# A change to a kernel

A Trainium2 kernel in raw Bass. Each change is traced through the code before it is run; then its result is given, and at the end why.

## The inputs

From the reference program:

~~~python
D_MODEL = 1024
BATCH = 1
SEQ = 1024
DEPTH = 1
DEC_BATCH = 8
DEC_SEQ = 8
PAST_LEN = 256
PAGE_SIZE = 128
HEAD_DIM = 64
N_HEADS = D_MODEL // HEAD_DIM
H_A = (3 * N_HEADS) // 8
G_B = N_HEADS // 4
H_C = N_HEADS - H_A - G_B
W_A = H_A * HEAD_DIM
W_B = G_B * HEAD_DIM
W_C = H_C * HEAD_DIM
MIX_WIDTH = W_A + W_B + W_C
GDN_CONV = 4
GDN_CHUNK = 64
CHUNK = 128
FOX_QBLOCK = 128
D_FF = 2816
FFN_CONV = 3
N_IN = 4 * W_A + 2 * H_A + 2 * W_B + 3 * W_C + H_C
EPS = 1e-6
NEG_INF = -1e30
kernel_name = 'hymba_gdn_gmlp_fox_convffn_step'
~~~

The reference program's inputs, by name, type and shape:

~~~text
x_prompt: float32 [1, 1024, 1024]
x_sample: float32 [8, 8, 1024]
state_gdn_conv: float32 [1, 8, 3, 1152]
state_gdn_S: float32 [1, 8, 6, 64, 64]
cache_fox_k: float32 [1, 20, 128, 6, 64]
cache_fox_v: float32 [1, 20, 128, 6, 64]
cache_fox_logf: float32 [1, 20, 128, 6]
state_ffn_conv: float32 [1, 8, 2, 5632]
page_table: int32 [8, 2]
c_prompt: float32 [1, 1024]
c_sample: float32 [8, 1024]
w_ada: float32 [1, 1024, 6144]
b_ada: float32 [1, 6144]
g_pre_mix: float32 [1, 1024]
g_post_mix: float32 [1, 1024]
g_pre_ffn: float32 [1, 1024]
g_post_ffn: float32 [1, 1024]
w_in: float32 [1, 1024, 3218]
w_out: float32 [1, 1024, 1024]
gdn_conv_w: float32 [1, 4, 1152]
gdn_A_log: float32 [1, 6]
gdn_dt_bias: float32 [1, 6]
gdn_norm_g: float32 [1, 64]
chunk_ln_g: float32 [1, 256]
chunk_ln_b: float32 [1, 256]
chunk_w_s: float32 [1, 4, 128, 128]
chunk_b_s: float32 [1, 4, 128]
fox_f_bias: float32 [1, 6]
w_up: float32 [1, 1024, 5632]
ffn_conv_w: float32 [1, 3, 5632]
w_down: float32 [1, 2816, 1024]
~~~

## The kernel

This version passes the check below. Parts that the changes do not touch are left out, as marked.

~~~python
from contextlib import ExitStack
import concourse.bass as bass
import numpy as np
from concourse import mybir
F32 = mybir.dt.float32
BF16 = mybir.dt.bfloat16
F32R = mybir.dt.float32r
I32 = mybir.dt.int32
ACT = mybir.ActivationFunctionType
ALU = mybir.AluOpType
AX = mybir.AxisListType
P = 128
D = 1024
KD = D // P
SEQ = 1024
NT = SEQ // P
NBATCH = 8
SSEQ = 8
NSAMP = NBATCH * SSEQ
TOK = SEQ + NSAMP
HD = 64
H_A, G_B, H_C = 6, 4, 6
W_A, W_B, W_C = H_A * HD, G_B * HD, H_C * HD
PAIRS = H_A // 2
PAGE = 128
# ... lines 26 to 122 left out
class Chain:
    def __init__(self, eng, sem, base=0):
        self.eng, self.sem, self.base, self.n = eng, sem, base, 0
    def link(self, ins, K=None):
        self.n += 1
        ins.then_inc(self.sem, 1)
        if K:
            wait_apart(self.eng, K, (self.sem, self.base + self.n))
        else:
            self.eng.wait_ge(self.sem, self.base + self.n)
def wait_apart(eng, K, *waits):
    waits = [(sem, n if isinstance(n, int) else eng.snap(eng.to_reg(n))) for sem, n in waits]
    eng.wait_ge(K.cst_in, 32)
    for sem, n in waits:
        eng.wait_ge(sem, n)
def after(eng, sem, n):
    if not (isinstance(n, int) and n <= 0):
        eng.wait_ge(sem, n)
def stage_semaphores(nc, own):
# ... lines 142 to 146 left out
    def sem(name, ahead=0):
        taken.append(nc.alloc_semaphore(name=name))
        if ahead:
            nc.sync.sem_inc(taken[-1], ahead)
        return taken[-1]
# ... lines 152 to 174 left out
def token_projection(nc, ctx, K):
    with ExitStack() as own:
        sem = stage_semaphores(nc, own)
        sb = lambda n, s, d=F32: own.enter_context(nc.sbuf_tensor(n, s, d))
# ... lines 179 to 206 left out
        st = sb("tp_st", [P, 6])
# ... lines 208 to 224 left out
        whi_set, wlo_d, wlo_p, sumsq, ms_set, r_set, xn_set, x_turned, h_set, h_chain, hi_set, lo_set, z_mm, z_out = (
            sem("tp_" + n) for n in ("whi_set wlo_d wlo_p sumsq ms_set r_set xn_set x_turned h_set h_chain hi_set lo_set "
# ... lines 227 to 232 left out
        def weights(s):
            return (wA, wB, wA)[s][:, :, :, 0:TM_PARTS[s][1]]
        @block.sync
        def _(sp):
# ... lines 237 to 239 left out
            def wa_load(g):
                if g not in TURNED:
                    after(sp, comb_out, g - 1)
                    sp.dma_start(br[:, g % 2], K.b_ada[g:g + 1].broadcast_to([NSEQ, 512])).then_inc(br_in[g % 2], 16)
# ... lines 244 to 270 left out
            for dst, src in ((gn[:], K.gn_d.broadcast_to([P, HD])), (lng[:], K.lng_d.broadcast_to([P, W_B])),
                             (lnb[:], K.lnb_d.broadcast_to([P, W_B])), (wsT[:], K.wsT_d), (wsT8[:], K.wsT8_d),
                             (bs[:], K.bs_d)):
                sp.dma_start(dst, src).then_inc(small_in, 16)
# ... lines 275 to 320 left out
        def _(pool):
# ... lines 322 to 324 left out
            def norm(t):
# ... lines 326 to 329 left out
                pool.tensor_tensor(ss[0:n, t % 2, 2:3], ss[0:n, t % 2, 1:2], mhalf[0:n], ALU.pow).then_inc(r_set, 1)
            def tril():
                pool.wait_ge(small_in, 96)
                pool.wait_ge(K.cst_in, 32)
                pool.tensor_tensor(wsT[:], wsT[:], K.tri.unsqueeze(1).broadcast_to([P, G_B, P]), ALU.mult).then_inc(ws_set, 1)
                pool.tensor_tensor(wsT8[:], wsT8[:], K.tri8.unsqueeze(1).broadcast_to([NSAMP, G_B, NSAMP]), ALU.mult)\
                    .then_inc(ws_set, 1)
            def lo(t):
                pool.wait_ge(hi_set, t + 1)
                pool.tensor_tensor(K.h_lo[:, :, cols(t)], hs[:, :, 0:ROWS[t]], K.h_hi[:, :, cols(t)], ALU.subtract).then_inc(lo_set, 1)
# ... lines 340 to 345 left out
            def split(r):
                s, i = r // 4, r % 4
                n = TM_PARTS[s][1]
                pool.wait_ge(whi_set, r + 1)
                pool.tensor_tensor(weights(s)[:, 1, 2 * i:2 * i + 2], raw[:, r % 2, :, 0:n], weights(s)[:, 0, 2 * i:2 * i + 2],
                                   ALU.subtract).then_inc(wlo_p, 1)
# ... lines 352 to 445 left out
        def _(act):
# ... lines 447 to 449 left out
            def norm(t):
# ... lines 451 to 453 left out
                act.wait_ge(r_set, t + 1)
# ... lines 455 to 459 left out
            def split(r):
                s, i = r // 4, r % 4
                n = TM_PARTS[s][1]
                act.wait_ge(raw_in[r % 2], 16 * (r // 2 + 1))
                if s == 2:
                    act.wait_ge(z_mm, NTT)
                act.activation(weights(s)[:, 0, 2 * i:2 * i + 2], raw[:, r % 2, :, 0:n], ACT.Copy).then_inc(whi_set, 1)
            def hi(t):
                act.wait_ge(h_set, t + 1)
                act.activation(K.h_hi[:, :, cols(t)], hs[:, :, 0:ROWS[t]], ACT.Copy).then_inc(hi_set, 1)
# ... lines 470 to 505 left out
        def _(dve):
            ln = Chain(dve, ln_chain)
            oc = Chain(dve, ob_chain)
            def take(g):
                dve.wait_ge(comb_mm, g + 1)
                if g in TURNED:
                    dve.tensor_tensor(modT[:, 4 * g:4 * g + 4, :], psC[:, 0:4 * NSEQ].rearrange("p (c n) -> p c n", c=4),
                                      bT[:, 4 * g:4 * g + 4].unsqueeze(2).broadcast_to([P, 4, NSEQ]), ALU.add).then_inc(comb_out, 1)
# ... lines 514 to 518 left out
            def split(r):
                s, i = r // 4, r % 4
                n = TM_PARTS[s][1]
                dve.wait_ge(whi_set, r + 1)
                dve.tensor_tensor(weights(s)[:, 1, 2 * i:2 * i + 2], raw[:, r % 2, :, 0:n], weights(s)[:, 0, 2 * i:2 * i + 2],
                                  ALU.subtract).then_inc(wlo_d, 1)
            def gains(n):
# ... lines 526 to 528 left out
                dve.scalar_tensor_tensor(K.gain[:, n], modT[:, scale * KD:(scale + 1) * KD, :], 1.0,
                                         K.gpre[:, n, :].unsqueeze(2).broadcast_to([P, KD, NSEQ]), ALU.add, ALU.mult).then_inc(g_done, 1)
                dve.tensor_copy(K.shift[:, n], modT[:, shift * KD:(shift + 1) * KD, :]).then_inc(g_done, 1)
                dve.wait_ge(g_done, 2 * n + 2)
            def h(t):
# ... lines 534 to 538 left out
                else:
                    chain = Chain(dve, h_chain)
                    for n, (o, a, b, op) in enumerate(made):
                        ins = dve.tensor_tensor(o, a, b, op)
# ... lines 543 to 545 left out
            def moments(t):
# ... lines 547 to 549 left out
                dve.bn_aggr(mv[0:n, 0:2], st[0:n]).then_inc(ln_var, 1)
# ... lines 551 to 568 left out
            def gate(t):
# ... lines 570 to 572 left out
                dve.tensor_tensor(g, g, gn[0:n].unsqueeze(1).broadcast_to([n, H_A, HD]), ALU.mult).then_inc(gate_set, 1)
# ... lines 574 to 598 left out
def feature_projection(nc, ctx, K):
    with ExitStack() as own:
        sem = stage_semaphores(nc, own)
        sb = lambda n, s, d=F32: own.enter_context(nc.sbuf_tensor(n, s, d))
# ... lines 603 to 631 left out
        sq_set, n_mm, r_set = sem("fp_sq_set"), sem("fp_n_mm"), sem("fp_r_set")
# ... lines 633 to 641 left out
        def _(sp):
            sp.dma_start(wf[:, 1], K.w_fm_d[1]).then_inc(w_in[1], 16)
            for dst, src in ((prev[:], K.gprev_d), (cw[:], K.gconv_d), (bias[:], K.bias_d), (reset[32:32 + H_A], K.reset_d[0:H_A]),
                             (reset[64:64 + H_A], K.reset_d[H_A:])):
                sp.dma_start(dst, src).then_inc(small_in, 16)
            sp.dma_start(K.vx[:, 0:NT], K.scr_v[0:SEQ].rearrange("(t p) n -> p t n", p=P)).then_inc(v_in, 16)
            sp.dma_start(K.vx[0:NSAMP, NT], K.scr_v[SEQ:TOK]).then_inc(v_in, 16)
            for i in range(FT):
# ... lines 650 to 653 left out
                if i == 1:
                    sp.wait_ge(row_dve, 10)
                    sp.dma_start(K.rows[R_LNB:R_LNB + H_A], logf[0:H_A]).then_inc(row_in, 16)
                    sp.dma_start(K.logf_out, logf[64:64 + H_C]).then_inc(k_out, 16)
                    sp.dma_start(K.scr_nd, K.rows[64:64 + H_C, 0:SEQ]).then_inc(k_out, 16)
                a = i - 3
                if 0 <= a < FT_A:
# ... lines 661 to 664 left out
                    if a < NQK:
                        sp.wait_ge(r_set, 3 * a + 3)
# ... lines 667 to 681 left out
        def _(pe):
            def norm(a, p):
# ... lines 684 to 687 left out
                else:
                    pe.wait_ge(r_set, 3 * a + 1)
# ... lines 690 to 696 left out
            for i in range(FT):
# ... lines 698 to 701 left out
                for kk in range(KD):
# ... lines 703 to 709 left out
                    if 0 <= t <= NT and kk == 1:
                        if t == 0:
                            pe.wait_ge(row_dve, 10)
                            pe.wait_ge(row_in, 32)
                            pe.wait_ge(r_set, 3 * NQK)
# ... lines 715 to 740 left out
            def split(i):
                pool.wait_ge(w_hi_set, i + 1)
                after(pool, fm_mm, i - 1)
                pool.tensor_tensor(w_lo[:, i % 2], K.w_fm_raw if i == 0 else wf[:, i % 2], w_hi[:, i % 2], ALU.subtract)\
                    .then_inc(w_lo_set, 1)
# ... lines 746 to 758 left out
        def _(act):
            act.wait_ge(zero_set, 3)
            def split(i):
                if i == 0:
                    act.wait_ge(K.w_fm_in, 16)
                else:
                    act.wait_ge(w_in[i % 2], 16 * (i // 2 + i % 2))
                after(act, fm_mm, i - 1)
                act.activation(w_hi[:, i % 2], K.w_fm_raw if i == 0 else wf[:, i % 2], ACT.Copy).then_inc(w_hi_set, 1)
            def thirds(dst, bank):
                return ((dst[:, 0:2 * THIRD].rearrange("p (a n) -> p a n", a=2), bank[:, 0:2, 0:THIRD]),
                        (dst[:, 2 * THIRD:SEQ], bank[:, 2, 0:REST]))
# ... lines 771 to 790 left out
            chain = Chain(act, row_act)
# ... lines 792 to 798 left out
            chain.link(act.activation(x[:, SEQ:TOK], sample, ACT.Identity, bias=bias[:, 0:1]))
            act.sem_inc(fm_out, 1)
            chain.link(act.activation(e, x, ACT.Abs))
            chain.link(act.activation(e, e, ACT.Exp, scale=-1.0))
            act.activation(nexpA[32:64], bias[32:64, 1:2], ACT.Exp)
            chain.link(act.activation(e, e, ACT.Ln, bias=1.0))
# ... lines 805 to 829 left out
        def _(dve):
            dve.wait_ge(small_in, 80)
            def conv(i):
                k = i % 2
                chain = Chain(dve, conv_chain, i * 6)
# ... lines 835 to 839 left out
                for tap in range(TAPS_A):
# ... lines 841 to 848 left out
                    if tap < TAPS_A - 1:
                        one.then_inc(conv_chain, 1)
                        chain.n += 1
                        chain.link(two)
                two.then_inc(conv_set, 1)
            def norm(a):
                after(dve, r_out, 16 * a)
                for p, (c, w) in enumerate(PIECES):
                    dve.wait_ge(n_mm, 3 * a + p + 1)
                    dve.tensor_scalar(rb[:, c:c + w], N_BANK[p][0:2, 0:w], EPS, float(HD) if a < PAIRS else 1.0, ALU.add, ALU.mult)\
                        .then_inc(r_set, 1)
            chain = Chain(dve, row_dve)
            x, e = rowx[:], rowe[:]
            r = slice(32, 32 + H_A)
            f = slice(64, 64 + H_C)
            dve.wait_ge(row_act, 4)
            dve.memset(K.rows[96:128, :], 0.0)
            chain.link(dve.scalar_tensor_tensor(K.rows[32:64, :], x[32:64], 0.0, e[32:64], ALU.max, ALU.add))
            chain.link(dve.scalar_tensor_tensor(logf[64:96], x[64:96], 0.0, e[64:96], ALU.min, ALU.subtract))
            chain.link(dve.scalar_tensor_tensor(logf[0:32], x[0:32], 0.0, e[0:32], ALU.min, ALU.subtract))
            chain.link(dve.tensor_scalar(K.rows[32:64, :], K.rows[32:64, :], nexpA[32:64], -1.0, ALU.mult, ALU.mult))
            chain.link(dve.tensor_scalar(K.rows[64:96, :], logf[64:96], -1.0, None, ALU.mult))
            chain.link(dve.tensor_copy(x[32:32 + H_A], K.rows[r, :]))
            chain.link(dve.tensor_copy(x[64:64 + H_C], K.rows[f, :]))
            chain.link(dve.tensor_tensor_scan(K.rows[r, :], reset[r], x[r], 0.0, ALU.mult, ALU.add))
            chain.link(dve.tensor_tensor_scan(K.rows[f, :], reset[f], x[f], 0.0, ALU.mult, ALU.add))
            g = K.rows[r, 0:SEQ].rearrange("p (t n) -> p t n", n=P)
            dve.tensor_tensor(K.rows[96:96 + H_A, 0:SEQ].rearrange("p (t n) -> p t n", n=P),
                              g[:, :, P - 1:P].broadcast_to([H_A, NT, P]), g, ALU.subtract)
            g = K.rows[r, SEQ:TOK].rearrange("p (t n) -> p t n", n=SSEQ)
            chain.link(dve.tensor_tensor(K.rows[96:96 + H_A, SEQ:TOK].rearrange("p (t n) -> p t n", n=SSEQ),
                                         g[:, :, SSEQ - 1:SSEQ].broadcast_to([H_A, NBATCH, SSEQ]), g, ALU.subtract))
# ... lines 881 to 888 left out
def forgetting_attention(nc, ctx, K):
    with ExitStack() as own:
        sem = stage_semaphores(nc, own)
        sb = lambda n, s, d=F32: own.enter_context(nc.sbuf_tensor(n, s, d))
        UNITS = PAIRS * NT
        QC = 2 * P
        nb = sb("fa_nb", [P, 2, 2, SEQ])
# ... lines 896 to 908 stand in the diff
        table = sb("ca_table", [1, NBATCH * NPAGE], I32)
        kp = sb("ca_k", [P, 2, PAIRS, PAST])
        vp = sb("ca_v", [P, 2, NPAGE, W_C])
        vo = sb("ca_vo", [SSEQ, 2, W_C])
        dn = sb("ca_dn", [R, 2, KEYS])
        qb = sb("ca_q", [P, 2, PAIRS, R])
# ... lines 915 to 918 left out
        own48 = sb("ca_own48", [R, NBATCH, SSEQ])
        (table_in, ca_clear, ca_q, own_mm, own_set, ca_dn, ca_s, ca_max, ca_p, ca_dg, ca_t, ca_pt, ca_v, ca_hi, ca_lo) = (
            sem("ca_" + n) for n in "table_in clear q own_mm own_set dn s max p dg t pt v hi lo".split())
        page_in = [sem("ca_page_in0"), sem("ca_page_in1")]
        LOADS = 16 * (3 * NPAGE + 1)
        FIRST = 2
# ... lines 925 to 935 stand in the diff
        done_dve = [sum(on_dve[:n + 1]) for n in range(len(groups))]
        block = own.enter_context(nc.Block())
        def transposed(eng, n):
            if on_dve[n]:
                eng.wait_ge(pt_dve, done_dve[n])
            else:
                eng.wait_ge(pt_act, done_act[n])
        def spread(eng, n):
# ... lines 944 to 966 stand in the diff
        def _(sp):
            def decays(j):
                for hh in range(2):
                    after(sp, max_set, 2 * NT * (j - 1))
                    sp.dma_start(nb[:, j % 2, hh], K.scr_nd[2 * j + hh:2 * j + hh + 1].broadcast_to([P, SEQ])).then_inc(nb_in[j % 2], 16)
            def pages(b):
                k, t = b % 2, SEQ + b * SSEQ
                after(sp, ca_v, b - 1)
                for pg in range(NPAGE):
                    v = sp.value_load(table[0:1, b * NPAGE + pg:b * NPAGE + pg + 1], min_val=0, max_val=NPOOL - 1)
                    rows = slice(pg * PAGE, (pg + 1) * PAGE)
                    sp.dma_start(kp[:, k, :, rows], K.ckT[bass.ds(v, 1)].rearrange("a p j n -> (a p) j n")).then_inc(page_in[k], 16)
                    sp.dma_start(vp[:, k, pg, :], K.cv[bass.ds(v, 1)].rearrange("a p n -> (a p) n")).then_inc(page_in[k], 16)
                    src = K.clf[bass.ds(v, 1)].rearrange("a p n -> (a p) n").unsqueeze(1).broadcast_to([H_C, SSEQ, PAGE])
                    sp.dma_start(dn[:, k, rows], src).then_inc(page_in[k], 16)
# ... lines 982 to 984 left out
            sp.wait_ge(table_in, 16)
            pages(0)
            decays(1)
            for b in range(1, NBATCH):
                pages(b)
                if b == 3:
# ... lines 991 to 996 stand in the diff
                t = SEQ + b * SSEQ
                after(pool, ca_s, b - 1)
# ... lines 999 to 1004 stand in the diff
                j, i = u // NT, u % NT
                n = (i + 1) * P
                after(pe, max_set, 2 * u)
                for c in range(0, n, 512):
                    w = min(512, n - c)
                    for hh in range(2):
                        r = rows_of[hh]
                        pe.matmul(psS[hh][:, c:c + w], K.qkc[r, j, i * P:(i + 1) * P], K.qkc[r, PAIRS + j, c:c + w],
                                  start=True, stop=(c + w < n))
                for hh in range(2):
# ... lines 1015 to 1036 stand in the diff
                        last = pe.matmul(psO[hh][rows_of[hh], c:QC], K.vx[:, b, (2 * j + hh) * HD:(2 * j + hh + 1) * HD], pt[:, hh, q % 2, b, c:QC],
                                         start=(b == 0), stop=(b == 2 * m + 1))
                        if b == 2 * m + 1:
                            last.then_inc(pv_mm, 1)
            def scores_c(b):
                pe.wait_ge(page_in[b % 2], LOADS * (b // 2 + 1))
                pe.wait_ge(ca_q, H_C * (b + 1))
                if b == 0:
                    pe.wait_ge(own_set, 1)
                ps = psO[1][0:R]
# ... lines 1047 to 1051 left out
            def turn_c(b):
# ... lines 1053 to 1056 left out
                pe.matmul(psO[1][0:SSEQ, NPAGE * R:(NPAGE + 1) * R], pc[:, PAST:KEYS], dgc[:], start=True, stop=True).then_inc(ca_t, 1)
# ... lines 1058 to 1069 left out
                last.then_inc(ca_v, 1)
            pe.wait_ge(c16_set, 1)
            pe.matmul(psO[1][0:R, 0:NSAMP], K.cst[64:64 + H_C, C_ROW48:C_ROW48 + R], K.rows[64:64 + H_C, SEQ:TOK], start=True, stop=True)\
                .then_inc(own_mm, 1)
            for u in range(UNITS + 2):
                if u < UNITS:
                    scores(u)
                if 1 <= u <= UNITS:
                    turn(u - 1)
                if u >= 3 and u % 2 == 1:
                    values((u - 3) // 2)
                b, step = divmod(u - FIRST, 3)
                if 0 <= b < NBATCH:
                    (scores_c, turn_c, values_c)[step](b)
        @block.scalar
        def _(act):
            def exp(u, hh):
# ... lines 1087 to 1093 stand in the diff
            def spread_c(b):
                act.wait_ge(ca_t, b + 1)
                after(act, ca_v, b)
                for ps, rows in free:
                    act.activation(ptc[rows, 0:NPAGE], ps[rows, 0:NPAGE * R].rearrange("p (c r) -> p c r", c=NPAGE), ACT.Copy)\
                        .then_inc(ca_pt, 1)
                act.activation(ptc[0:SSEQ, NPAGE], psO[1][0:SSEQ, NPAGE * R:(NPAGE + 1) * R], ACT.Copy).then_inc(ca_pt, 1)
            for u in range(UNITS + 2):
                before = mine(u - 1, False) if 0 < u <= UNITS else []
                half = len(before) // 2
                for hh in range(2):
                    if u < UNITS:
                        exp(u, hh)
                    for n in (before[:half], before[half:])[hh]:
# ... lines 1108 to 1119 stand in the diff
                    .then_inc(ca_hi, 1)
        @block.vector
        def _(dve):
            dve.tensor_copy(c16[:], K.cst[:, C_ID:C_ID + 2 * P]).then_inc(c16_set, 1)
            chain = Chain(dve, at_chain)
            def maximum(u, hh):
# ... lines 1126 to 1129 left out
                dve.wait_ge(s_mm, 2 * u + hh + 1)
                if u >= 2:
                    dve.wait_ge(t_mm, group_of[u - 2, hh, i_last(u - 2)] + 1)
                chain.link(dve.tensor_tensor_reduce(pb[:, u % 2, hh, 0:n], psS[hh][:, 0:n], nb[:, j % 2, hh, 0:n], 1.0, -3e38,
                                                    ALU.add, ALU.max, st[:, u % 2, hh, 0:1]))
                dve.tensor_scalar(st[:, u % 2, hh, 1:2], st[:, u % 2, hh, 0:1], -1.0, None, ALU.mult).then_inc(max_set, 1)
            def i_last(u):
# ... lines 1137 to 1144 stand in the diff
                dve.tensor_scalar(dn[:, b % 2, PAST:KEYS], own48[:, b], dn[:, b % 2, PAST - 1:PAST], None, ALU.add).then_inc(ca_dn, 1)
            def maximum_c(b):
                dve.wait_ge(ca_dn, b + 1)
                dve.wait_ge(ca_s, b + 1)
                after(dve, ca_t, b)
                chain.link(dve.tensor_tensor_reduce(pc[:], psO[1][0:R, 0:KEYS], dn[:, b % 2], 1.0, -3e38, ALU.add, ALU.max, stc[:, 0:1]))
                dve.tensor_scalar(stc[:, 1:2], stc[:, 0:1], -1.0, None, ALU.mult).then_inc(ca_max, 1)
            def scale_c(b):
                dve.wait_ge(ca_p, b + 1)
                chain.link(dve.reciprocal(stc[:, 3:4], stc[:, 2:3]))
                dve.tensor_scalar(dgc[:], K.ident[0:R, 0:R], stc[:, 3:4], None, ALU.mult).then_inc(ca_dg, 1)
            caus = K.cst[0:R, C_CAUS:C_CAUS + SSEQ].unsqueeze(1).broadcast_to([R, NBATCH, SSEQ])
            dve.wait_ge(own_mm, 1)
            chain.link(dve.tensor_tensor(own48[:], psO[1][0:R, 0:NSAMP].rearrange("p (b s) -> p b s", s=SSEQ), caus, ALU.add))
            dve.sem_inc(own_set, 1)
            one = K.cst[0:R, C_TRI + P - 1:C_TRI + P].broadcast_to([R, PAST])
            for u in range(UNITS + 2):
                b, step = divmod(u - FIRST, 3)
                if u < UNITS:
                    maximum(u, 0)
                    maximum(u, 1)
                if step == 1 and 0 <= b < NBATCH:
                    scale_c(b)
                if 1 <= u <= UNITS:
                    for n in mine(u - 1, True):
                        spread(dve, n)
                if u < UNITS:
# ... lines 1172 to 1179 stand in the diff
                    maximum_c(b)
                if step == 2 and 0 <= b < NBATCH - 1:
                    decay_c(b + 1)
            for e, (ps, rows) in enumerate(free):
                dve.wait_ge(ca_hi, e + 1)
                dve.tensor_tensor(K.h_lo[rows, 5:8, SEQ:TOK], ps[rows, OUT:512].rearrange("p (j t) -> p j t", j=PAIRS),
                                  K.h_hi[rows, 5:8, SEQ:TOK], ALU.subtract).then_inc(ca_lo, 1)
def delta_rule(nc, ctx, K):
    with ExitStack() as own:
        sem = stage_semaphores(nc, own)
        sb = lambda n, s, d=F32: own.enter_context(nc.sbuf_tensor(n, s, d))
# ... lines 1191 to 1194 left out
        GROUP = [[0]] + [[2 * g - 1, 2 * g] for g in range(1, NG)]
# ... lines 1196 to 1213 left out
        T = sb("dr_T", [P, 2, H, P])
        TT = sb("dr_TT", [P, 2, H, P])
        X = sb("dr_X", [P, H, P])
        ot = sb("dr_ot", [P, 2, H, P])
# ... lines 1218 to 1224 left out
        S = sb("dr_S", [P, PAIRS, HD])
# ... lines 1226 to 1229 left out
        bank = [own.enter_context(nc.psum_tensor(f"dr_ps{i}", [P, 512], F32)) for i in range(8)]
# ... lines 1231 to 1240 left out
        (ex_set, ex0_set, x_mm, x_set, y_mm, t_set, tt_set, tt6_set, kq_mm, r_set, r_chain, oq_set, vn_mm, vn_set, s_mm, o_mm,
         s2_set, s_set, osb_set, sq_set, red_set, rn_chain, rn_set, oo_set, og_set, ot_mm, h_set, hh_set) = (
            sem("dr_" + n) for n in ("ex_set ex0_set x_mm x_set y_mm t_set tt_set tt6_set kq_mm r_set r_chain oq_set vn_mm vn_set s_mm "
# ... lines 1244 to 1250 left out
        half = [slice(0, HD), slice(HD, P)]
        group_of = {i: g for g, members in enumerate(GROUP) for i in members}
# ... lines 1253 to 1257 left out
        def substitute(eng, g, first=0, last=15):
            nb = H * blocks(GROUP[g][0]) * len(GROUP[g])
            k = g % 2
            chain = Chain(eng, sub_chain, 30 * g + 2 * first)
            if first == 0:
                eng.wait_ge(m_in[k], sum(16 * len(GROUP[x]) for x in range(k, g + 1, 2)))
                eng.wait_ge(bt_init, 1 + NG)
            m, w = bm[0:nb, k], bt[0:nb, g]
            for r in range(first, last):
# ... lines 1267 to 1269 left out
                chain.link(eng.tensor_tensor(x, m[:, r, r + 1:16].unsqueeze(2).broadcast_to([nb, left, done]),
                                             w[:, r, 0:done].unsqueeze(1).broadcast_to([nb, left, done]), ALU.mult))
                chain.link(eng.tensor_tensor(rest, rest, x, ALU.subtract))
            if last < 15:
                return
            if g >= 2:
                eng.wait_ge(t_out[g - 2], 32)
            eng.tensor_copy(btT[0:nb, k].rearrange("p r c -> p c r"), w).then_inc(sub_set, 1)
        @block.sync
        def _(sp):
# ... lines 1280 to 1304 left out
            def spread(g):
                sp.wait_ge(t_out[g], 32)
                for i in GROUP[g]:
                    n, nb = SIZE[i], blocks(i)
                    for w in range(2):
                        src = K.scr_T[w, i, 0:H * nb].rearrange("(h b) (r c) -> h b r c", h=H, r=16)
                        sp.dma_start(td[0:n, i, w], src.rearrange("h b r c -> (b r) h c")).then_inc(td_in[g], 16)
# ... lines 1312 to 1361 left out
        def _(pool):
# ... lines 1363 to 1371 left out
            def expand(i, w):
                n, nb = SIZE[i], blocks(i)
                dst = (T, TT)[w][0:n, i % 2, :, 0:n].rearrange("p h (b c) -> p h b c", c=16)
                src = td[0:n, i, w].unsqueeze(2).broadcast_to([n, H, nb, 16])
                mask = dc[0:n, D_BD:D_BD + n].rearrange("p (b c) -> p b c", c=16).unsqueeze(1).broadcast_to([n, H, nb, 16])
                pool.wait_ge(td_in[group_of[i]], 32 * len(GROUP[group_of[i]]))
                return pool.tensor_tensor(dst, src, mask, ALU.mult)
            def masked(i, l):
                mask = dc[:, D_LVL + l * P:D_LVL + (l + 1) * P].unsqueeze(1).broadcast_to([P, H, P])
                pool.wait_ge(la_in[i % 3], 32 * (i // 3 + 1))
                pool.tensor_tensor(ot[:, l], la[:, i % 3, 1], mask, ALU.mult).then_inc(ex_set, 1)
# ... lines 1383 to 1416 left out
            for i in range(NP):
                if i:
                    pool.wait_ge(s_set, i)
                    pool.tensor_tensor(S2[:], S[:], K.gl[:, :, i - 1:i].broadcast_to([P, PAIRS, HD]), ALU.mult).then_inc(s2_set, 1)
# ... lines 1421 to 1431 left out
        def _(pe):
# ... lines 1433 to 1540 left out
            def new_values(i):
                n = SIZE[i]
                ps = C[2] if i else C[3]
                pe.wait_ge(r_set, i + 1)
# ... lines 1545 to 1554 left out
            def outputs(i):
# ... lines 1556 to 1558 left out
                if i:
# ... lines 1560 to 1565 left out
                    last.then_inc(s_mm, 1)
# ... lines 1567 to 1646 left out
        def _(act):
            def high(p):
                c, w = PIECES[p]
                act.wait_ge(mix_mm, p + 1)
                if p == 0:
                    act.wait_ge(p_zero, 1)
                act.activation(parts[0:2 * H, c:c + w], mixed_in[p][0:2 * H, 0:w], ACT.Copy).then_inc(p_hi, 1)
                act.wait_ge(p_mid, p + 1)
                act.activation(parts[32:32 + 2 * H, c:c + w], mid[:, 0:w], ACT.Copy).then_inc(p_out, 1)
# ... lines 1656 to 1702 left out
            def mixed(i):
                n, c0 = SIZE[i], START[i]
                act.wait_ge(ot_mm, i + 1)
                act.activation(K.h_hi[:, 0:3, c0:c0 + n], C[0][:, 0:3 * n].rearrange("p (j c) -> p j c", j=3), ACT.Copy).then_inc(hh_set, 1)
                act.activation(K.h_hi[:, 3:5, c0:c0 + n], C[1][:, 0:2 * n].rearrange("p (j c) -> p j c", j=2), ACT.Copy).then_inc(hh_set, 1)
# ... lines 1708 to 1739 left out
        def _(dve):
# ... lines 1741 to 1757 left out
            def split(p):
                c, w = PIECES[p]
                after(dve, p_lo, p)
                dve.wait_ge(p_hi, p + 1)
                dve.tensor_tensor(less[:, 0:w], mixed_in[p][0:2 * H, 0:w], parts[0:2 * H, c:c + w], ALU.subtract).then_inc(p_less, 1)
                dve.wait_ge(p_less, p + 1)
                after(dve, p_out, p)
                dve.tensor_copy(mid[:, 0:w], less[:, 0:w]).then_inc(p_mid, 1)
                dve.wait_ge(p_mid, p + 1)
                dve.tensor_tensor(parts[64:SPLIT, c:c + w], less[:, 0:w], mid[:, 0:w], ALU.subtract).then_inc(p_lo, 1)
# ... lines 1768 to 1771 left out
            def t_of(i, l, g):
# ... lines 1773 to 1775 left out
                dve.tensor_tensor(T[:, i % 2, g::2], T[:, i % 2, g::2], a, ALU.subtract).then_inc(t_set, 1)
                dve.wait_ge(y_mm, 10 * p + 4 * l + 2 * g + 2)
                dve.tensor_tensor(TT[:, i % 2, g::2], TT[:, i % 2, g::2], b, ALU.subtract).then_inc(tt_set, 1)
            def residual(i):
# ... lines 1780 to 1790 left out
                dve.tensor_tensor(R[0:n], bv[0:n, i], R[0:n], ALU.subtract).then_inc(r_set, 1)
# ... lines 1792 to 1810 left out
            def mixed(i):
                n, c0 = SIZE[i], START[i]
                for w, (a, b) in enumerate(((0, 3), (3, 5))):
                    dve.wait_ge(hh_set, 2 * i + w + 1)
                    dve.tensor_tensor(K.h_lo[:, a:b, c0:c0 + n], C[w][:, 0:(b - a) * n].rearrange("p (j c) -> p j c", j=b - a),
                                      K.h_hi[:, a:b, c0:c0 + n], ALU.subtract).then_inc(h_set, 1)
            def state(i):
                dve.wait_ge(s_mm, i)
# ... lines 1819 to 1860 left out
def output_projection(nc, ctx, K):
    with ExitStack() as own:
        sem = stage_semaphores(nc, own)
        sb = lambda n, s, d=F32: own.enter_context(nc.sbuf_tensor(n, s, d))
        NTT = NT + 1
        ROWS = [P] * NT + [NSAMP]
        RAW, FRONT = 4, 3
# ... lines 1868 to 1878 left out
        psO = [own.enter_context(nc.psum_tensor(f"op_psO{i}", [P, D], F32)) for i in range(FRONT)]
# ... lines 1880 to 1890 left out
        def _(sp):
# ... lines 1892 to 1896 left out
            sp.dma_start(gp[:], K.gpost_d[0:1].broadcast_to([P, D])).then_inc(g_in, 16)
            sp.dma_start(gg[:, 0], K.scr[0:1, 2 * D:3 * D].broadcast_to([P, D])).then_inc(g_in, 16)
            for b in range(NBATCH):
                sp.dma_start(gg[b * SSEQ:(b + 1) * SSEQ, 1], K.scr[b + 1:b + 2, 2 * D:3 * D].broadcast_to([SSEQ, D])).then_inc(g_in, 16)
# ... lines 1901 to 1908 left out
        def _(pool):
# ... lines 1910 to 1919 left out
            def lo(t):
                pool.wait_ge(hi_set, t + 1)
                pool.tensor_tensor(K.h_lo[:, :, cols(t)], hf[:, :, 0:ROWS[t]], K.h_hi[:, :, cols(t)], ALU.subtract).then_inc(lo_set, 1)
# ... lines 1923 to 1960 left out
        def _(act):
            def step(t):
                n, k = ROWS[t], t % 2
                act.wait_ge(mm, t + 1)
                act.activation(junk[0:n], psO[t % FRONT][0:n, :], ACT.Square, accum_out=ss[0:n, k, 0:1]).then_inc(sq_set, 1)
# ... lines 1966 to 1971 left out
            def hi(t):
                act.wait_ge(h2_set, t + 1)
                act.activation(K.h_hi[:, :, cols(t)], hf[:, :, 0:ROWS[t]], ACT.Copy).then_inc(hi_set, 1)
# ... lines 1975 to 1985 left out
        def _(dve):
            for kk in range(KD):
                dve.wait_ge(whi_set, kk + 1)
                dve.tensor_tensor(wo[:, 1, kk], raw[:, kk % RAW], wo[:, 0, kk], ALU.subtract).then_inc(wlo_set, 1)
# ... lines 1990 to 1993 left out
            def residual(t):
                n, k = ROWS[t], t % 2
                dve.wait_ge(r_set, t + 1)
# ... lines 1997 to 2003 left out
            def h2(t):
# ... lines 2005 to 2009 left out
                else:
                    chain = Chain(dve, h2_chain)
                    for n, (o, a, b, op) in enumerate(made):
                        ins = dve.tensor_tensor(o, a, b, op)
# ... lines 2014 to 2021 left out
def ffn_up(nc, ctx, K):
    with ExitStack() as own:
        sem = stage_semaphores(nc, own)
        sb = lambda n, s, d=F32: own.enter_context(nc.sbuf_tensor(n, s, d))
# ... lines 2026 to 2189 left out
        def _(pool):
            for k in range(2):
                pool.memset(zp[:, k, 0:TAPS_F - 1], 0.0).then_inc(zero_set, 1)
            def lo(j, o):
                pool.wait_ge(hi_set, split_at(j, o))
                pool.tensor_tensor(w_lo[:, o], block_of(j, o), w_hi[:, o], ALU.subtract).then_inc(lo_set, 1)
            def front_sums(j):
# ... lines 2197 to 2201 left out
                pool.tensor_tensor(sums[:, 1], a11, a21, ALU.subtract).then_inc(s_set, 1)
# ... lines 2203 to 2206 left out
            def middle_sum(j):
                pool.wait_ge(lo_set, split_at(j, S3))
                pool.wait_ge(s_set, 4 * (j - 1) + 2)
                pool.tensor_tensor(sums[:, 1], sums[:, 0], a11, ALU.subtract).then_inc(s_set, 1)
            def back_sum(j):
# ... lines 2212 to 2214 left out
                pool.tensor_tensor(sums[:, 0], a12, sums[:, 1], ALU.subtract).then_inc(s_set, 1)
            def whole(c):
                after(pool, td, 9 * (c - 1) + 5)
                pool.tensor_tensor(tmp[:, 2], K.h_hi[:, HK + c, HALF:TOK], K.h_lo[:, HK + c, HALF:TOK], ALU.add).then_inc(f_set, 1)
                after(pool, td, 9 * (c - 1) + 6)
                pool.tensor_tensor(tmp[:, 3], K.h_hi[:, HK + c, 0:HALF], K.h_lo[:, HK + c, 0:HALF], ALU.add).then_inc(f_set, 1)
            def low4(c):
                pool.wait_ge(th_set, 4 * c + 4)
                pool.tensor_tensor(t_lo[:, T4, c], tmp[:, 7], t_hi[:, T4, c], ALU.subtract).then_inc(l4_set, 1)
# ... lines 2224 to 2281 left out
        def _(act):
# ... lines 2283 to 2297 left out
            def high(c):
                for n, (t, slot) in enumerate(((T1, 4), (T3, 6), (T2, 5), (T4, 7))):
                    act.wait_ge(td, 9 * c + 3 + n)
                    act.activation(t_hi[:, t, c], tmp[:, slot], ACT.Copy).then_inc(th_set, 1)
# ... lines 2302 to 2369 left out
        def _(dve):
            def factors(c):
                f12, f11, f22, f21, t1, t2, t3, t4 = (tmp[:, n] for n in range(8))
                after(dve, td, 9 * c)
                dve.tensor_tensor(f12, K.h_hi[:, c, HALF:TOK], K.h_lo[:, c, HALF:TOK], ALU.add).then_inc(td, 1)
                dve.tensor_tensor(f11, K.h_hi[:, c, 0:HALF], K.h_lo[:, c, 0:HALF], ALU.add).then_inc(td, 1)
                dve.wait_ge(td, 9 * c + 2)
                dve.tensor_tensor(t1, f12, f11, ALU.subtract).then_inc(td, 1)
                dve.wait_ge(f_set, 2 * c + 1)
                dve.tensor_tensor(t3, f22, f12, ALU.subtract).then_inc(td, 1)
                dve.wait_ge(td, 9 * c + 3)
                dve.tensor_tensor(t2, f22, t1, ALU.subtract).then_inc(td, 1)
# ... lines 2382 to 2388 left out
            def conv(j, k):
                i = 2 * j + k
                chain = Chain(dve, chain_s, i * 2)
# ... lines 2392 to 2472 left out
        sem = stage_semaphores(nc, own)
        sb = lambda n, s, d=F32: own.enter_context(nc.sbuf_tensor(n, s, d))
# ... lines 2475 to 2492 left out
        both = sb("fd_both", [P, D])
# ... lines 2494 to 2674 left out
def build(nc, A, O):
    K = Kernel()
    with ExitStack() as ctx:
        sb = lambda stack, n, s, d=F32, side="left": stack.enter_context(nc.sbuf_tensor(n, s, d, side=side))
        sem = lambda n: ctx.enter_context(nc.semaphore(n))
        K.x, K.cT, K.w_ada, K.b_ada, K.b_adaT, K.cst_d, K.gpre_d = A["x"], A["cT"], A["w_ada"], A["b_ada"], A["b_adaT"], A["cst"], A["gpre"]
        K.dcst_d = A["dcst"]
        K.w_tm_d, K.gn_d, K.lng_d, K.lnb_d, K.wsT_d, K.wsT8_d, K.bs_d = (A[n] for n in "w_tm gn lng lnb wsT wsT8 bs".split())
        K.w_fm_d, K.gprev_d, K.gconv_d, K.bias_d, K.reset_d = (A[n] for n in "w_fm gprev gconv bias reset".split())
        K.page_table, K.ckT, K.cv, K.clf, K.s0_d = (A[n] for n in "page_table ckT cv clf s0".split())
        K.w_out_d, K.gpost_d, K.w_up_d, K.fprev_d, K.fconv_d, K.w_down_d = (
            A[n] for n in "w_out gpost w_up fprev fconv w_down".split())
        K.y, K.v_out, K.chunk_v, K.p_gconv, K.s_gconv, K.k_out, K.logf_out, K.p_S, K.s_S, K.p_fconv, K.s_fconv = (
            O[n] for n in "y v chunk_v p_gconv s_gconv k logf p_S s_S p_fconv s_fconv".split())
        K.scr = nc.dram_tensor("scr_mod", (NSEQ, 6 * D), F32).ap()
        K.scr_x = nc.dram_tensor("scr_x1", (TOK, D), F32).ap()
        K.scr_tok = nc.dram_tensor("scr_tok", (TOK, W_A + W_B), F32).ap()
        K.scr_qkv = nc.dram_tensor("scr_qkv", (NT + 1, P, FT_A, P), F32).ap()
        scr_la = nc.dram_tensor("scr_la", (NT + 1, H_A * (P * P + P)), F32).ap()
        scr_lq = nc.dram_tensor("scr_lq", (NT + 1, P, H_A * P), F32).ap()
        K.la_at = lambda i, n, a: (head_squares(scr_la[i], n) if a else
                                   scr_lq[i, 0:n, 0:H_A * n].rearrange("s (h t) -> s h t", t=n))
        K.la_blocks = lambda i, n: diagonal_blocks(scr_la[i], n)
        K.scr_T = nc.dram_tensor("scr_T", (2, NT + 1, 8 * H_A, 256), F32).ap()
        K.scr_v = nc.dram_tensor("scr_v", (TOK, W_C), F32).ap()
        K.scr_nd = nc.dram_tensor("scr_nd", (H_C, SEQ), F32).ap()
        K.scr_y = nc.dram_tensor("scr_y", (KF, P, TOK), F32).ap()
        K.cst_in = sem("cst_in")
        K.y_kept = [sem(f"y_kept{k}") for k in range(2)]
        with ExitStack() as mixer, ExitStack() as up:
            K.h_hi, K.h_lo = (sb(up, n, [P, KD, TOK], F32R) for n in ("h_hi", "h_lo"))
# ... lines 2706 to 2768 left out
    before = lambda s: np.ascontiguousarray(s.reshape(*s.shape[:2], -1, P).transpose(3, 2, 0, 1))
# ... lines 2770 to 2821 left out
~~~

## The check

Each version is built for the chip and then run in the instruction-level simulator with its race detector on. The run must end, and the outputs must be finite and agree with the reference within bounds. A version can fail by a data race, a semaphore race, a deadlock, NaN or inf, wrong values, a read of memory that it has not written, or a refusal by the build. The simulator fills memory that was never written with NaN and refuses most reads of bytes that still belong to an earlier tile. The race detector takes semaphore waits and drains, with what follows from them, as order. Queue order serves between TensorE's matmuls and transposes, except in the row-tile case below; on another engine it does not order a compute instruction's write after an earlier compute instruction's read, whatever the distance. It also counts as data races, when nothing orders them, two engines on one PSUM bank and 32-partition quadrant, reads included; two matmuls from different row tiles of one tiling mode into one bank and quadrant; and two Pool instructions in which different Q7 cores both read or both write the same 16 partitions, the cores being counted from each operand's start partition. A wait on an engine's compute instruction covers its earlier compute instructions. Most reads of SBUF or PSUM bytes last written under another tensor's name are refused, padding included.

## Change 1, to the kernel above

~~~diff
--- before.py
+++ after.py
@@ -896,13 +896,14 @@
         pb = sb("fa_p", [P, 2, 2, SEQ])
         pt = sb("fa_pt", [P, 2, 2, NT, QC])
         st = sb("fa_st", [P, 2, 2, 4])
-        dg = sb("fa_dg", [P, 2, 2, P])
+        bq = sb("fa_bq", [P, 2, QC])
+        ot = sb("fa_ot", [P, QC])
         c16 = sb("fa_c16", [P, 2 * P], BF16)
         psS = [own.enter_context(nc.psum_tensor(f"fa_psS{i}", [P, SEQ], F32)) for i in range(2)]
         psT = [own.enter_context(nc.psum_tensor(f"fa_psT{i}", [P, 4, P], F32)) for i in range(2)]
         psO = [own.enter_context(nc.psum_tensor(f"fa_psO{i}", [P, 512], F32)) for i in range(2)]
-        c16_set, s_mm, at_chain, max_set, p_set, t_mm, pt_act, pt_dve, pv_mm, dg_set, o_act, o_dve = (
-            sem("fa_" + n) for n in "c16_set s_mm at_chain max_set p_set t_mm pt_act pt_dve pv_mm dg_set o_act o_dve".split())
+        c16_set, s_mm, at_chain, max_set, p_set, t_mm, pt_act, pt_dve, pv_mm, r_set, o_set, o_act, o_lo = (
+            sem("fa_" + n) for n in "c16_set s_mm at_chain max_set p_set t_mm pt_act pt_dve pv_mm r_set o_set o_act o_lo".split())
         nb_in = [sem("fa_nb_in0"), sem("fa_nb_in1")]
         R = H_C * SSEQ
         KEYS = PAST + SSEQ
@@ -925,11 +926,13 @@
         OUT = 512 - PAIRS * NSAMP
         rows_of = [slice(0, HD), slice(HD, P)]
         free = [(psO[1], rows_of[0]), (psO[0], rows_of[1])]
+        WEIGHTS = 2
         groups = []
         for u in range(UNITS):
             for hh in range(2):
                 for b in range(0, u % NT + 1, 4):
                     groups.append((u, hh, b, min(4, u % NT + 1 - b)))
+            groups.append((u, WEIGHTS, 0, 1))
         group_of = {g[:3]: n for n, g in enumerate(groups)}
         on_dve = [n % 2 == 1 for n in range(len(groups))]
         done_act = [sum(not d for d in on_dve[:n + 1]) for n in range(len(groups))]
@@ -944,23 +947,20 @@
             u, hh, b, size = groups[n]
             q, i = u // 2, u % NT
             eng.wait_ge(t_mm, n + 1)
-            if q >= 2:
-                eng.wait_ge(pv_mm, 2 * (q - 2) + hh + 1)
-            dst, src = pt[:, hh, q % 2, b:b + size, (i % 2) * P:(i % 2 + 1) * P], psT[n % 2][:, 0:size, :]
+            if hh == WEIGHTS:
+                after(eng, o_set, 2 * (q - 1))
+                dst, src = bq[:, q % 2, (i % 2) * P:(i % 2 + 1) * P], psT[n % 2][:, 0, :]
+            else:
+                if q >= 2:
+                    eng.wait_ge(pv_mm, 2 * (q - 2) + hh + 1)
+                dst, src = pt[:, hh, q % 2, b:b + size, (i % 2) * P:(i % 2 + 1) * P], psT[n % 2][:, 0:size, :]
             if on_dve[n]:
                 eng.tensor_copy(dst, src).then_inc(pt_dve, 1)
             else:
                 eng.activation(dst, src, ACT.Copy).then_inc(pt_act, 1)
-        def output(eng, q, hh):
+        def mixed(q):
             j, m = q // (NT // 2), q % (NT // 2)
-            at = rows_of[hh], 5 + j, slice(m * QC, (m + 1) * QC)
-            src = psO[hh][rows_of[hh], 0:QC]
-            if eng is nc.scalar:
-                eng.wait_ge(pv_mm, 2 * q + hh + 1)
-                eng.activation(K.h_hi[at], src, ACT.Copy).then_inc(o_act, 1)
-            else:
-                eng.wait_ge(o_act, 2 * q + hh + 1)
-                eng.tensor_tensor(K.h_lo[at], src, K.h_hi[at], ALU.subtract).then_inc(o_dve, 1)
+            return slice(0, P), 5 + j, slice(m * QC, (m + 1) * QC)
         def mine(u, dve):
             return [n for n, g in enumerate(groups) if g[0] == u and on_dve[n] == dve]
         @block.sync
@@ -991,6 +991,9 @@
                     decays(2)
         @block.gpsimd
         def _(pool):
+            def lows(q):
+                pool.wait_ge(o_act, q + 1)
+                pool.tensor_tensor(K.h_lo[mixed(q)], ot[:], K.h_hi[mixed(q)], ALU.subtract).then_inc(o_lo, 1)
             pool.memset(qb[:], 0.0).then_inc(ca_clear, 1)
             pool.wait_ge(ca_clear, 1)
             for b in range(NBATCH):
@@ -999,6 +1002,12 @@
                 for h in range(H_C):
                     r = rows_of[h % 2]
                     pool.tensor_copy(qb[r, b % 2, h // 2, h * SSEQ:(h + 1) * SSEQ], K.qkc[r, h // 2, t:t + SSEQ]).then_inc(ca_q, 1)
+                if b:
+                    pool.wait_ge(ca_q, H_C * (b + 1))
+                    lows(b - 1)
+                    pool.wait_ge(o_lo, b)
+            for q in range(NBATCH - 1, UNITS // 2):
+                lows(q)
         @block.tensor
         def _(pe):
             def scores(u):
@@ -1015,22 +1024,27 @@
                     pe.matmul(psS[hh][:, i * P:n], c16[:, 0:P], c16[:, P:2 * P], start=False, stop=True).then_inc(s_mm, 1)
             def turn(u):
                 for hh in range(2):
-                    pe.wait_ge(dg_set, 2 * u + hh + 1)
+                    pe.wait_ge(p_set, 2 * u + hh + 1)
                     for b in range(0, u % NT + 1, 4):
                         n = group_of[u, hh, b]
                         if n >= 2:
                             transposed(pe, n - 2)
                         for x in range(groups[n][3]):
-                            last = pe.matmul(psT[n % 2][:, x, :], pb[:, u % 2, hh, (b + x) * P:(b + x + 1) * P], dg[:, u % 2, hh, :],
-                                             start=True, stop=True)
+                            last = pe.transpose(psT[n % 2][:, x, :], pb[:, u % 2, hh, (b + x) * P:(b + x + 1) * P], K.ident)
                         last.then_inc(t_mm, 1)
+                n = group_of[u, WEIGHTS, 0]
+                transposed(pe, n - 2)
+                pe.wait_ge(r_set, 2 * u + 2)
+                for hh in range(2):
+                    last = pe.matmul(psT[n % 2][rows_of[hh], 0, :], st[:, u % 2, hh, 3:4].broadcast_to([P, HD]), K.ident, start=True, stop=True)
+                last.then_inc(t_mm, 1)
             def values(q):
                 j, m = q // (NT // 2), q % (NT // 2)
                 for hh in range(2):
                     for u in (2 * q, 2 * q + 1):
                         for b in range(0, u % NT + 1, 4):
                             transposed(pe, group_of[u, hh, b])
-                after(pe, o_dve, 2 * q)
+                after(pe, o_set, 2 * q)
                 for b in range(2 * m + 2):
                     c = P if b == 2 * m + 1 else 0
                     for hh in range(2):
@@ -1087,7 +1101,12 @@
                 n = (u % NT + 1) * P
                 act.wait_ge(max_set, 2 * u + hh + 1)
                 p = pb[:, u % 2, hh, 0:n]
+                if u >= 2:
+                    act.wait_ge(t_mm, group_of[u - 2, WEIGHTS, 0] + 1)
                 act.activation(p, p, ACT.Exp, bias=st[:, u % 2, hh, 1:2], accum_out=st[:, u % 2, hh, 2:3]).then_inc(p_set, 1)
+            def high(q):
+                act.wait_ge(o_set, 2 * q + 2)
+                act.activation(K.h_hi[mixed(q)], ot[:], ACT.Copy).then_inc(o_act, 1)
             def exp_c(b):
                 act.wait_ge(ca_max, b + 1)
                 act.activation(pc[:], pc[:], ACT.Exp, bias=stc[:, 1:2], accum_out=stc[:, 2:3]).then_inc(ca_p, 1)
@@ -1108,12 +1127,12 @@
                         spread(act, n)
                 if (u - FIRST) % 3 == 2 and 0 <= (u - FIRST) // 3 < NBATCH:
                     spread_c((u - FIRST) // 3)
-                if u >= 3 and u % 2 == 1:
-                    output(act, (u - 3) // 2, 0)
-                    output(act, (u - 3) // 2, 1)
+                if u >= 4 and u % 2 == 0:
+                    high((u - 4) // 2)
                 b, step = divmod(u - FIRST, 3)
                 if step == 0 and 0 <= b < NBATCH:
                     exp_c(b)
+            high(UNITS // 2 - 1)
             act.wait_ge(ca_v, NBATCH)
             for ps, rows in free:
                 act.activation(K.h_hi[rows, 5:8, SEQ:TOK], ps[rows, OUT:512].rearrange("p (j t) -> p j t", j=PAIRS), ACT.Copy)\
@@ -1137,8 +1156,14 @@
                 return (u % NT) // 4 * 4
             def scale(u, hh):
                 dve.wait_ge(p_set, 2 * u + hh + 1)
-                chain.link(dve.reciprocal(st[:, u % 2, hh, 3:4], st[:, u % 2, hh, 2:3]))
-                dve.tensor_scalar(dg[:, u % 2, hh, :], K.ident, st[:, u % 2, hh, 3:4], None, ALU.mult).then_inc(dg_set, 1)
+                dve.reciprocal(st[:, u % 2, hh, 3:4], st[:, u % 2, hh, 2:3]).then_inc(r_set, 1)
+            def output(q, hh):
+                dve.wait_ge(pv_mm, 2 * q + hh + 1)
+                for u in (2 * q, 2 * q + 1):
+                    transposed(dve, group_of[u, WEIGHTS, 0])
+                after(dve, o_lo, q)
+                r = rows_of[hh]
+                dve.tensor_tensor(ot[r, :], psO[hh][r, 0:QC], bq[r, q % 2, :], ALU.mult).then_inc(o_set, 1)
             def decay_c(b):
                 dve.wait_ge(page_in[b % 2], LOADS * (b // 2 + 1))
                 chain.link(dve.tensor_tensor_scan(dn[:, b % 2, 0:PAST], one, dn[:, b % 2, 0:PAST], 0.0, ALU.mult, ALU.subtract))
@@ -1172,8 +1197,8 @@
                     scale(u, 0)
                     scale(u, 1)
                 if u >= 3 and u % 2 == 1:
-                    output(dve, (u - 3) // 2, 0)
-                    output(dve, (u - 3) // 2, 1)
+                    output((u - 3) // 2, 0)
+                    output((u - 3) // 2, 1)
                 if step == 0 and 0 <= b < NBATCH:
                     if b == 0:
                         decay_c(0)
~~~

### Trace

1. The diff, hunk by hunk.
- Hunk 1: `dg` goes; `bq` [P,2,QC] and `ot` [P,QC] come; `dg_set`, `o_dve` give way to `r_set`, `o_set`, `o_lo`.
- Hunk 2: one group `(u, WEIGHTS, 0, 1)` per unit; group numbers and `on_dve` parity shift.
- Hunk 3: `spread` copies `psT[n % 2][:, 0, :]` into `bq` after `o_set`; `output` goes, `mixed(q)` comes.
- Hunks 4, 5: Pool `lows(q)` writes `K.h_lo` from `ot` and `K.h_hi`.
- Hunk 6: `turn` waits on `p_set`, uses `pe.transpose`, adds two matmuls from `st` column 3; `values` waits on `o_set`.
- Hunks 7, 8: `exp` gains a `t_mm` wait; `high(q)` copies `ot` to `K.h_hi`.
- Hunks 9, 10: `scale` only takes the reciprocal; DVE `output` writes `ot`.

2. Numbers. UNITS = 24, q = 0..11, QC = 256. Unit 0 has groups 0, 1 and weights 2; unit 1 has 3, 4, 5; units with i >= 4 have five. The bank is `n % 2` and the engine is `on_dve[n]`, so `psT[0]` is read by ACT alone and `psT[1]` by DVE alone. The weights group 2 of unit 0 waits `transposed(pe, 0)`, its bank's previous reader. `t_mm` rises once per group in group order, so `n + 1` still counts correctly.

3. Values. `st[..., 3:4].broadcast_to([P, HD])` as stationary and `K.ident` as moving give out[m, t] = 1/sum[t] on partitions `rows_of[hh]`, 128 columns. `bq[r, q % 2, (i % 2) * P...]` then lines up with the query columns of `psO[hh][r, 0:QC]`. The two matmuls start at partitions 0 and 64 of one bank with K = 128: different quadrants, the same row tile. Whether the builder takes a step-0 stationary operand, the Trainium skill does not say; the partition dimension steps normally and 64 columns rule out the fast weight load. The transpose is fp32 into an fp32 `psT`.

4. Can `reciprocal(u)` overwrite `st[:, u % 2, hh, 3]` before the weights matmul of u-2 read it? `scale` waits `p_set >= 2u+hh+1`, and `exp(u)` first waits `t_mm >= group_of[u-2, WEIGHTS, 0] + 1`. Ordered. That wait follows `r_set >= 2(u-2)+2` on PE, so the accumulator write to column 2 in `exp(u)` also follows `reciprocal(u-2)`, the order the dropped `chain.link` and `dg_set` used to carry. Columns 0 and 1: `maximum(u)` waits on the last transpose group of u-2, which waited `p_set` of `exp(u-2)`. `pb` reuse rests on that same wait.

5. `ot` is single. `output(q)` waits `o_lo >= q`: `lows(q-1)` finished, and it waited `o_act >= q`, so `high(q-1)` finished too. `high(q)` waits `o_set >= 2q+2`, both halves. For q = 0 nothing reads earlier, and both halves of `ot` are written under that name before `high(0)`. `bq[:, q % 2]` is rewritten after `o_set >= 2(q-1)`, which is both halves of `output(q-2)`; q = 0, 1 need no wait. `output` waits on both weights spreads through `transposed`, its own DVE copies included.

6. Pool neighbours. `lows(b-1)` is fenced by `ca_q >= 6(b+1)` before and `o_lo >= b` after. The tail runs `lows(7..11)`: `lows(q)` waits `o_act >= q+1`, which follows `output(q)`, which waited `o_lo >= q`. So each follows the previous one, and `lows(7)` follows the last copies through `lows(6)`. All operands start at partition 0 and lie in SBUF. The passing code already has Pool write `K.h_lo` with this form in `lo(t)`.

7. Deadlock on Pool's order? Pool runs copies(b), `lows(b-1)`, copies(b+1). Copies(b) need `ca_s >= b-1`, from `scores_c(b-2)` at PE trip 3b-4. `output(b)` at DVE trip 2b+3 needs `lows(b-1)`. b = 7: trip 17 for both; `scores_c(5)` follows `values(7)` in PE trip 17 and needs only copies(5), while `values(8)` at trip 19 is the first to need `output(7)`. Conversely `scores_c(b)` at trip 3b+2 needs copies(b), behind `lows(b-2)`, from `high(b-2)` at ACT trip 2b: earlier. b = 1: `lows(0)` needs `high(0)` at trip 4, after `output(0)` at trip 3. Trip 25 holds `values(11)` and `output(11)`; the trailing `high(11)` follows. `exp(u)` waits on PE trip u-1, whose weights matmul needs `scale(u-2)` and spreads of the same unit issued earlier. No cycle.

8. The `psO` banks are shared with the cache path through the `free` quadrants: `psO[1]` rows 0-63 and `psO[0]` rows 64-127. `output` reads `psO[0][0:64]` and `psO[1][64:128]`, the same quadrants as before, and these are disjoint from `free`. `values(q)` writes them after `o_set >= 2q`; the only reader now is DVE `output`, after `pv_mm`. `values` increments `pv_mm` for hh 0 on the last b before hh 1's last matmul, which goes to the other bank. No new conflict.

9. Waits that left with the old `output`: ACT's `pv_mm` waits and DVE's `o_act` waits. Did they order cache accesses? `spread_c(b)` waits `ca_t` and `ca_v`; `maximum_c` waits `ca_s`, `ca_t`. `scores_c(b)` writes `psO[1][0:R]` after `spread_c(b-1)` read it; on PE `values_c(b-1)` stands between and consumes `ptc`. Its body (1058-1069) is left out. The `psS` reuse (`max_set`) and `pt` reuse (`pv_mm` in `spread`) are unchanged. The last ACT copies write sample columns of `K.h_hi`, disjoint from the prompt columns that `lows` reads.

10. Semaphore ambiguity. `o_set`, `r_set` come from DVE alone, `o_act` from ACT, `o_lo` from Pool; each has one producer in order. Nothing waits `o_lo >= 12` in the printed lines; the stage end (`stage_semaphores`, the block exit) is left out, and the old last `o_dve` increments were in the same position, with DVE's final `ca_lo` likewise unawaited in print. `at_chain` simply has fewer links.

11. Space and precision. SBUF: `dg` took 2 KiB, `bq` plus `ot` take 3 KiB, growth 1 KiB; the total cannot be formed. PSUM is unchanged. Unnormalised probabilities are at most 1, and the scaling moves after the product in fp32, so values stay within rounding.

12. Weighing. No certain fault appears in the printed lines. The riskiest new access is the rewrite of `st` column 3 against the weights matmul, closed by `act.wait_ge(t_mm, group_of[u - 2, WEIGHTS, 0] + 1)`; next is `ot` reuse, closed by `after(dve, o_lo, q)`. Remaining doubt lies with the broadcast stationary operand at build and with the stage end. The forecast is a pass.

Verdict before the run: it passes the check (chance of passing: 70 in 100).

### Result

The version passed the check. It also gave the right result on a Trainium2 chip.

## Why change 1 passed

A near version failed with a data race:

~~~text
PsumBankConflict: PSUM bank conflict (core 0): PE WRITE(fa_psO0) and the earlier DVE READ(fa_psO0) both use PSUM bank 6, partitions 0-31, and nothing orders them: the earlier instruction is DVE instruction #328 and engine PE is only synchronized with DVE instructions through #327.
Prior Instruction I-5725 : DVE TensorTensor wait:S[fa_bq_set]>=1 out=[dt.float32@fa_ot_set:[[256, 64], [1, 256]]] in=[dt.float32@fa_psO0_set:[[512, 64], [1, 256]], dt.float32@fa_bq_set:[[256, 64], [1, 256]]] op=AluOpType.mult  update:S[fa_o_set]++1
[cut]
~~~

From that version to this one (the hunks that bear on the fault; 6 others are left out):

~~~diff
--- before.py
+++ after.py
@@ -927,4 +927,5 @@
         rows_of = [slice(0, HD), slice(HD, P)]
         free = [(psO[1], rows_of[0]), (psO[0], rows_of[1])]
+        WEIGHTS = 2
         groups = []
         for u in range(UNITS):
@@ -932,4 +933,5 @@
                 for b in range(0, u % NT + 1, 4):
                     groups.append((u, hh, b, min(4, u % NT + 1 - b)))
+            groups.append((u, WEIGHTS, 0, 1))
         group_of = {g[:3]: n for n, g in enumerate(groups)}
         on_dve = [n % 2 == 1 for n in range(len(groups))]
@@ -946,7 +948,11 @@
             q, i = u // 2, u % NT
             eng.wait_ge(t_mm, n + 1)
-            if q >= 2:
-                eng.wait_ge(pv_mm, 2 * (q - 2) + hh + 1)
-            dst, src = pt[:, hh, q % 2, b:b + size, (i % 2) * P:(i % 2 + 1) * P], psT[n % 2][:, 0:size, :]
+            if hh == WEIGHTS:
+                after(eng, o_set, 2 * (q - 1))
+                dst, src = bq[:, q % 2, (i % 2) * P:(i % 2 + 1) * P], psT[n % 2][:, 0, :]
+            else:
+                if q >= 2:
+                    eng.wait_ge(pv_mm, 2 * (q - 2) + hh + 1)
+                dst, src = pt[:, hh, q % 2, b:b + size, (i % 2) * P:(i % 2 + 1) * P], psT[n % 2][:, 0:size, :]
             if on_dve[n]:
                 eng.tensor_copy(dst, src).then_inc(pt_dve, 1)
@@ -1025,12 +1033,10 @@
                             last = pe.transpose(psT[n % 2][:, x, :], pb[:, u % 2, hh, (b + x) * P:(b + x + 1) * P], K.ident)
                         last.then_inc(t_mm, 1)
-            def weights(u):
-                q, c = u // 2, QC + (u % 2) * P
+                n = group_of[u, WEIGHTS, 0]
+                transposed(pe, n - 2)
                 pe.wait_ge(r_set, 2 * u + 2)
-                if u % 2 == 0:
-                    after(pe, bq_set, 2 * q)
                 for hh in range(2):
-                    last = pe.matmul(psO[hh][rows_of[hh], c:c + P], st[:, u % 2, hh, 3:4].broadcast_to([P, HD]), K.ident, start=True, stop=True)
-                last.then_inc(b_mm, 1)
+                    last = pe.matmul(psT[n % 2][rows_of[hh], 0, :], st[:, u % 2, hh, 3:4].broadcast_to([P, HD]), K.ident, start=True, stop=True)
+                last.then_inc(t_mm, 1)
             def values(q):
                 j, m = q // (NT // 2), q % (NT // 2)
@@ -1162,8 +1160,9 @@
             def output(q, hh):
                 dve.wait_ge(pv_mm, 2 * q + hh + 1)
-                dve.wait_ge(bq_set, 2 * q + hh + 1)
+                for u in (2 * q, 2 * q + 1):
+                    transposed(dve, group_of[u, WEIGHTS, 0])
                 after(dve, o_lo, q)
                 r = rows_of[hh]
-                dve.tensor_tensor(ot[r, :], psO[hh][r, 0:QC], bq[r, :], ALU.mult).then_inc(o_set, 1)
+                dve.tensor_tensor(ot[r, :], psO[hh][r, 0:QC], bq[r, q % 2, :], ALU.mult).then_inc(o_set, 1)
             def decay_c(b):
                 dve.wait_ge(page_in[b % 2], LOADS * (b // 2 + 1))
~~~

The new matmuls that broadcast the reciprocal need a PSUM target that no other engine touches at that time. The Trainium skill page "PSUM — Partial Sum Buffer" states the rule: two engines on one bank and quadrant collide even at disjoint columns. The check counts this as a race.

The near version wrote `psO[hh][rows_of[hh], c:c + P]` with `c = QC + (u % 2) * P`, columns 256 to 511. DVE `output` reads columns 0 to 255 of the same quadrants. `weights(u)` waited on `r_set` and `bq_set`, never on `o_set`. The message names the read, I-5725, waiting `bq_set>=1`: `output(0, 0)` at trip 3. The instruction that writes is cut from the message. It is likely `weights(3)` at trip 4. Its wait `r_set >= 8` reaches `scale(3, 1)`, the DVE instruction just before that `output`, which fits #327 against #328.

This version writes `psT[n % 2][rows_of[hh], 0, :]` as one more group. `transposed(pe, n - 2)` orders it after the bank's last reader, and `eng.wait_ge(t_mm, n + 1)` orders the copy into `bq` after it. The quadrants that `output` reads are now written, in the printed lines, only by `values`, behind `after(pe, o_set, 2 * q)`.

The trace in hindsight. Steps 2 and 8 decided it: the weights matmul waits on its `psT` bank's previous reader, and `values(q)` waits `o_set >= 2q`. Step 7 is false in calling `values(8)` at trip 19 the first to need `output(7)`: `high(7)` waits `o_set >= 16` at ACT trip 18. That is still after trip 17, so the step's conclusion stands. Step 10 is right that the old last `o_dve` increments also went unawaited in print, but they are a weak precedent: they came from DVE, ahead of its final `ca_lo` instructions, whereas the unawaited last `o_lo` comes from Pool. Step 9 rested on the left-out `values_c`, and step 10 on the left-out stage end. The result settles both open doubts: the build took the broadcast stationary operand, the chip run gave right values with it, and the check raised nothing at the stage end.

To carry over. When a change places a new matmul output in PSUM, list every engine that touches that bank and 32-partition quadrant, whatever the columns. Then find the wait that orders the new write after each earlier reader on odd and even trips alike.
